# A change to a kernel

A Trainium2 kernel in raw Bass. Each change is traced through the code before it is run; then its result is given, and at the end why.

## The inputs

From the reference program:

~~~python
D_MODEL = 1024
BATCH = 1
SEQ = 256
DEPTH = 2
N_MIXERS = 2
N_RWKV_LAYERS = (DEPTH + 1) // 2
N_GMLP_LAYERS = DEPTH // 2
N_MEM = 256
RWKV_HEAD = 64
RWKV_HEADS = D_MODEL // RWKV_HEAD
LORA_DECAY = 64
LORA_AAA = 64
LORA_GATE = 160
GN_EPS = 64e-5
GMLP_CHUNK = 128
GMLP_WIDTH = 2 * D_MODEL
GMLP_GROUP_DIM = 128
GMLP_GROUPS = GMLP_WIDTH // GMLP_GROUP_DIM
XATTN_HEADS = 4
XATTN_HEAD_DIM = D_MODEL // XATTN_HEADS
D_FF = 2816
RMS_EPS = 1e-6
N_A_LAYERS = DEPTH // 2
N_B_LAYERS = DEPTH - N_A_LAYERS
A_HEADS = 8
A_KEY_DIM = 128
A_VAL_DIM = D_MODEL // A_HEADS
A_FORGET_DIM = A_HEADS * A_KEY_DIM
A_VAL_WIDTH = A_HEADS * A_VAL_DIM
A_IN_WIDTH = 2 * A_FORGET_DIM + 2 * A_VAL_WIDTH
A_CHUNK = 64
B_WINDOWS = (128, 512, 2048)
B_DILATIONS = (1, 4, 16)
B_GROUPS = 3
B_HEADS = 16
B_HEAD_DIM = D_MODEL // B_HEADS
B_QKV_WIDTH = B_GROUPS * B_HEADS * B_HEAD_DIM
B_BLOCK = 128
NUM_BUCKETS = 32
MAX_DISTANCE = 2048
EPS = 1e-6
_drawn_inputs = setup_inputs
def setup_inputs(seed=0):
    out = dict(first_inputs(seed))
    for name, value in second_inputs(seed + 1).items():
        if name != "x":
            out[name + "_2"] = value
    return out
def setup_inputs(seed=0):
    import zlib
    import numpy as np
    out = dict(_drawn_inputs(seed))
    spreads = {}
    factors = {'mem_norm': 4.624,
     'xattn_norm': 7.285,
     'rwkv_w1': 3.633,
     'rwkv_w2': 3.595,
     'rwkv_k_k': 2.846,
     'rwkv_ln_b': 6.795,
     'gmlp_v_norm': 5.664,
     'k_gain_2': 4.108,
     'b_q_gain_2': 3.857}
    for name, (base, spread) in spreads.items():
        noise = np.random.default_rng([zlib.crc32(name.encode()), seed]).standard_normal(out[name].shape)
        drawn = base * np.exp(spread * noise) if base else spread * noise
        out[name] = __import__('jax').numpy.asarray(drawn.astype(out[name].dtype))
    for name, factor in factors.items():
        out[name] = (out[name] * factor).astype(out[name].dtype)
    return out
~~~

## The kernel

This version passes the check below. Parts that the changes do not touch are left out, as marked.

~~~python
from contextlib import ExitStack
import math
import numpy as np
import concourse.bass as bass
from concourse import mybir
F32 = mybir.dt.float32
F32R = mybir.dt.float32r
I32 = mybir.dt.int32
ALU = mybir.AluOpType
ACT = mybir.ActivationFunctionType
AX = mybir.AxisListType
P = 128
T = 256
# ... lines 14 to 59 left out
def square_masks():
    r, c = np.arange(P)[:, None], np.arange(P)[None, :]
    same = r // CHUNK == c // CHUNK
    m = {"identity": r == c, "ones": r + c >= 0, "head_ones": same,
# ... lines 64 to 71 left out
def column_masks():
    low = (np.arange(P) < CHUNK).astype(np.float32)
    cols = [low, 1 - low, -low, low - 1, np.full(P, EPS), np.full(P, 64e-5), np.ones(P),
# ... lines 75 to 78 left out
MASKS = ["identity", "ones", "head_ones", "strict", "incl", "causal"] + [f"pair{lv}" for lv in range(7)] + ["pair0_lower", "reset"]
def bias_constants():
# ... lines 81 to 91 left out
    pick = np.kron(np.eye(GROUPS), np.ones((1, 16))).astype(np.float32)
    return table, pick
def plan(blocks):
    st = []
    for b in blocks:
# ... lines 97 to 106 left out
        elif b.startswith("xattn"):
            st.extend(Stage(f"{b}_{x}", NC, 1, 8) for x in "qo")
# ... lines 109 to 153 left out
class Resources:
    def __init__(self, nc, ctx, io, counts):
# ... lines 156 to 163 left out
        self.X = sb("X", [P, NC, T])
        self.R = sb("R", [P, T])
        self.STD = sb("STD", [P, T])
        self.SQSUM = sb("SQSUM", [P, T])
# ... lines 168 to 190 left out
        self.bank = [ctx.enter_context(nc.psum_tensor(f"bank{b}", [P, 512], F32)) for b in range(8)]
        self.ident, self.ones, self.head_ones = self.mask("identity"), self.mask("ones"), self.mask("head_ones")
# ... lines 193 to 200 left out
        self.ss_ready, self.std_ready, self.rstd_ready = sem("sumsq_ready"), sem("std_ready"), sem("rstd_ready")
# ... lines 202 to 207 left out
        self.x_loaded = [sem(f"x_half{h}_loaded") for h in range(2)]
# ... lines 209 to 223 left out
    def mask(self, name, n=1):
        i = MASKS.index(name)
        return self.masks[:, i, :] if n == 1 else self.masks[:, i:i + n, :]
    def v1(self, name, c):
        return self.vec[:, COL[name] + c:COL[name] + c + 1]
    def col(self, i):
        return self.cols[:, i:i + 1]
class Shared:
    def __init__(self, k, blocks):
        self.k, self.blocks = k, blocks
        self.stages, self.n_slabs, self.rows = plan(blocks)
        self.stage = {s.name: s for s in self.stages}
        self.split_n = {"act": 0, "dve": 0, "pe": 0}
        self.square_n = {"act": 0, "dve": 0, "pe": 0}
        self.norm_n = {"act": 0, "dve": 0, "pe": 0}
    def act_hi(self, act, s, q, width, turn):
        k, w = self.k, width * P
        if not width:
            return
        act.wait_ge(k.landed[q], 16 * (turn + 1))
        if not (isinstance(s, int) and s < RING):
            act.wait_ge(k.slab_used, s - (RING - 1))
        act.activation(k.hi[:, q, :w], k.raw[:, q, :w], ACT.Copy).then_inc(k.hi_ready, 1)
    def dve_lo(self, dve, s, q, width):
        k = self.k
        if not width:
            return
        w = width * P
        dve.wait_ge(k.hi_ready, s + 1)
        dve.tensor_tensor(k.lo[:, q, :w], k.raw[:, q, :w], k.hi[:, q, :w].bitcast(F32),
                          ALU.subtract).then_inc(k.lo_ready, 1)
    def sp_stage(self, sp, st):
        k = self.k
        src, w = (k.io["w8"], 8 * P) if st.width == 8 else (k.io["w11"], WIDE * P)
        def body(i, shift):
            for q in range(RING):
                s = st.base + RING * i + q
                if not (isinstance(s, int) and s < RING):
                    sp.wait_ge(k.lo_ready, s - (RING - 1))
                sp.dma_start(k.raw[:, q, :w], src[bass.ds(st.row + shift + RING * i + q, 1), :, :].rearrange(
                    "a p w -> p (a w)")).then_inc(k.landed[q], 16)
        if st.name == "gmlp_uv":
            half = st.iters // 2
            with sp.Fori(0, half) as i:
                body(i, RING * half)
            with sp.Fori(half, st.iters) as i:
                body(i, -RING * half)
            return
        first = 1 if st.base == 0 else 0
        if first:
            body(0, 0)
        if st.iters - first > 1:
            with sp.Fori(first, st.iters) as i:
                body(i, 0)
        elif st.iters > first:
            body(first, 0)
    def sp_slab(self, sp, q, row):
        k, w = self.k, 8 * P
        sp.dma_start(k.raw[:, q, :w], k.io["w8"][row:row + 1, :, :].rearrange("a p w -> p (a w)")).then_inc(k.landed[q], 16)
    def pe_slab(self, pe, s, bank, moving, ready=None, chunks=range(NC), first=True, whole=True, spare=3):
        k, q = self.k, s % RING
        pe.wait_ge(k.lo_ready, s + 1)
        pe.wait_ge(k.banks_freed, RING + s + 1 - spare)
        out = bank[:, :T]
        for kc in chunks:
            if ready:
                ready(kc)
            xh, xl = moving(kc)
            wh, wl = (w[:, q, kc * P:(kc + 1) * P] for w in (k.hi, k.lo))
            last = kc == NC - 1
            pe.matmul(out, wh, xh, start=first and kc == 0, stop=False)
            pe.matmul(out, wh, xl, start=False, stop=False)
# ... lines 296 to 301 stand in the diff
    def keys_lo(self, dve, c):
        k = self.k
        dve.wait_ge(k.kv_hi, c + 1)
        dve.scalar_tensor_tensor(k.Kl[:, c, :], k.X[:, c, :], k.v1("kv_norm", c), k.Kh[:, c, :].bitcast(F32),
                                 ALU.mult, ALU.subtract).then_inc(k.kv_lo, 1)
    def act_stage(self, act, st, follow=None, between=None):
        k = self.k
        def body(i, ahead):
            for q in range(RING):
                if follow:
                    follow(i, q)
                self.act_hi(act, st.base + RING * i + q + RING, q, ahead, st.base // RING + i + 1)
        run(act, st, body, between)
    def pe_stage(self, pe, st, moving, ready, between=None, after_first=None, late=False, rest=False, chunks_first=False, pair=False):
        k = self.k
        def first_pair(middle):
            for chunks in (range(st.width - 1), range(st.width - 1, st.width)):
                if chunks.start and middle:
                    middle()
                for q in range(2):
                    s, last = st.base + q, chunks.stop == st.width
                    if not last:
                        pe.wait_ge(k.lo_ready, s + 1)
                        pe.wait_ge(k.banks_freed, s + 1)
                    for kc in chunks:
                        ready(0, kc)
                        xh, xl = moving(0, kc)
                        wh, wl = (w[:, q, kc * P:(kc + 1) * P] for w in (k.hi, k.lo))
                        pe.matmul(k.bank[q][:, :T], wh, xh, start=kc == 0, stop=False)
                        pe.matmul(k.bank[q][:, :T], wh, xl, start=False, stop=False)
                        mm = pe.matmul(k.bank[q][:, :T], wl, xh, start=False, stop=last)
                    if last:
                        mm.then_inc(k.slab_used, 1)
        def body(i, skip=0):
            for q in range(skip, RING):
                s, kg = st.base + RING * i + q, q % st.per_tile
                pe.wait_ge(k.lo_ready, s + 1)
                if kg == 0:
                    pe.wait_ge(k.banks_freed, s + 1)
                out = k.bank[q - kg][:, :T]
                for kc in range(st.width):
                    if q < st.per_tile:
                        ready(kg, kc)
                    xh, xl = moving(kg, kc)
                    wh, wl = (w[:, q, kc * P:(kc + 1) * P] for w in (k.hi, k.lo))
                    first, last = kg == kc == 0, kg == st.per_tile - 1 and kc == st.width - 1
                    pe.matmul(out, wh, xh, start=first, stop=False)
                    pe.matmul(out, wh, xl, start=False, stop=False)
                    mm = pe.matmul(out, wl, xh, start=False, stop=last)
                mm.then_inc(k.slab_used, 1)
        def by_chunks():
            for kc in range(st.width):
                ready(0, kc)
                for q in range(RING):
                    if kc == 0:
                        pe.wait_ge(k.lo_ready, st.base + q + 1)
                        pe.wait_ge(k.banks_freed, st.base + q + 1)
                    xh, xl = moving(0, kc)
                    wh, wl = (w[:, q, kc * P:(kc + 1) * P] for w in (k.hi, k.lo))
                    pe.matmul(k.bank[q][:, :T], wh, xh, start=kc == 0, stop=False)
                    pe.matmul(k.bank[q][:, :T], wh, xl, start=False, stop=False)
                    mm = pe.matmul(k.bank[q][:, :T], wl, xh, start=False, stop=kc == st.width - 1)
                    if kc == st.width - 1:
                        mm.then_inc(k.slab_used, 1)
        if between:
            assert st.iters == 2
            body(0)
            between()
            body(1)
        elif chunks_first:
            by_chunks()
            with pe.Fori(1, st.iters) as i:
                body(i)
        elif rest:
            with pe.Fori(1, st.iters) as i:
                body(i)
        elif after_first:
            first_pair(None if late else after_first)
            if pair:
                return
# ... lines 382 to 387 stand in the diff
            with pe.Fori(0, st.iters) as i:
                body(i)
    def pe_first_stage(self, pe, st, late=False, pair=False):
        self.split_n["pe"] += NC
        self.pe_stage_h(pe, st, lambda: self.norm(pe, "pe"), late, pair=pair)
    def pe_stage_h(self, pe, st, after_first=None, late=False, rest=False, pair=False):
        k, n = self.k, self.split_n["pe"] - NC
        self.pe_stage(pe, st, lambda kg, kc: (k.Hh[:, kc, :], k.Hl[:, kc, :]),
                      lambda kg, kc: pe.wait_ge(k.h_lo, n + kc + 1), after_first=after_first, late=late, rest=rest, pair=pair)
    def dve_project(self, dve, st, dest, scaled=True, before=None, between=None):
        k = self.k
        if scaled:
            dve.wait_ge(k.rstd_ready, self.norm_n["dve"])
        def body(i, ahead):
            for q in range(RING):
                s = st.base + RING * i + q
                dve.wait_ge(k.slab_used, s + 1)
                if before:
                    before(i, q)
                if scaled:
                    ins = dve.tensor_tensor(dest(i, q), k.bank[q][:, :T], k.R[:], ALU.mult)
                else:
                    ins = dve.tensor_copy(dest(i, q), k.bank[q][:, :T])
                ins.then_inc(k.banks_freed, 1)
                self.dve_lo(dve, s + RING, q, ahead)
        run(dve, st, body, between)
    def prep(self, eng, e, src, gain, c, split=True, square=True, wait=None):
        k = self.k
        ns, nq = self.split_n[e] + c, self.square_n[e] + c
        if e == "act":
            if wait:
                wait(c)
            if split:
                eng.activation(k.Hh[:, c, :], src[:, c, :], ACT.Copy, scale=k.v1(gain, c)).then_inc(k.h_hi, 1)
            if square:
                if nq >= 2:
                    eng.wait_ge(k.sq_added, nq - 1)
                eng.activation(k.SQ[:, c % 2, :], src[:, c, :], ACT.Square).then_inc(k.sq_ready, 1)
        else:
            if split:
                eng.wait_ge(k.h_hi, ns + 1)
                eng.scalar_tensor_tensor(k.Hl[:, c, :], src[:, c, :], k.v1(gain, c),
                                         k.Hh[:, c, :].bitcast(F32), ALU.mult, ALU.subtract).then_inc(k.h_lo, 1)
            if square:
                eng.wait_ge(k.sq_ready, nq + 1)
                if c == 0:
                    if self.norm_n["dve"]:
                        eng.wait_ge(k.ss_ready, self.norm_n["dve"])
                    ins = eng.tensor_copy(k.SQSUM[:], k.SQ[:, 0, :])
                else:
                    eng.wait_ge(k.sq_added, nq)
                    ins = eng.tensor_tensor(k.SQSUM[:], k.SQSUM[:], k.SQ[:, c % 2, :], ALU.add)
                ins.then_inc(k.sq_added, 1)
    def prep_all(self, eng, e, src, gain, split=True, square=True, wait=None):
        for c in range(NC):
            self.prep(eng, e, src, gain, c, split, square, wait)
        self.prepped(e, split, square)
    def prepped(self, e, split=True, square=True):
        self.split_n[e] += NC * split
        self.square_n[e] += NC * square
    def act_resid(self, act, st, gain, keys=False):
        k, split = self.k, gain not in UNSPLIT
        for c in range(NC):
            s = st.base + c * st.per_tile
            if st.per_tile == 1:
                self.act_hi(act, s + RING, s % RING, st.width if s + RING < st.base + st.slabs else st.ahead, s // RING + 1)
            if gain:
                self.prep(act, "act", k.X, gain, c, split,
                          wait=lambda _: act.wait_ge(k.banks_freed, RING + s + st.per_tile))
            if keys and c:
                self.keys_hi(act, c - 1)
            for kg in range(st.per_tile if st.per_tile > 1 else 0):
                w = st.width if s + kg + RING < st.base + st.slabs else st.ahead
                self.act_hi(act, s + kg + RING, (s + kg) % RING, w, (s + kg) // RING + 1)
        if gain:
            self.prepped("act", split)
            act.preload_act_table(ACT.Sqrt)
    def dve_resid(self, dve, st, coef, gain, keys=False):
        k, split = self.k, gain not in UNSPLIT
        late = st.per_tile == 1
        def prepare(c):
            dve.wait_ge(k.banks_freed, RING + st.base + (c + 1) * st.per_tile)
            self.prep(dve, "dve", k.X, gain, c, split)
        for c in range(NC):
            s = st.base + c * st.per_tile
            dve.wait_ge(k.slab_used, s + st.per_tile)
            dve.scalar_tensor_tensor(k.X[:, c, :], k.bank[s % RING][:, :T], coef, k.X[:, c, :],
                                     ALU.mult, ALU.add).then_inc(k.banks_freed, st.per_tile)
            if gain and late and c:
                prepare(c - 1)
            if gain and (c == NC - 1 or not late):
                prepare(c)
            if keys and c:
                self.keys_lo(dve, c - 1)
            for kg in range(st.per_tile):
                w = st.width if s + kg + RING < st.base + st.slabs else st.ahead
                self.dve_lo(dve, s + kg + RING, (s + kg) % RING, w)
        if gain:
            self.prepped("dve", split)
    def norm(self, eng, e, then=None):
        k, n = self.k, self.norm_n[e]
        if e == "pe":
            self.square_n["pe"] += NC
            if not n:
                eng.wait_ge(k.masks_loaded, 16 * 2)
            eng.wait_ge(k.sq_added, self.square_n["pe"])
            eng.matmul(k.bank[4][:, :T], k.ones, k.SQSUM[:], start=True, stop=True).then_inc(k.ss_ready, 1)
        elif e == "act":
            eng.wait_ge(k.ss_ready, n + 1)
            if n:
                eng.wait_ge(k.rstd_ready, n)
            eng.activation(k.STD[:], k.bank[4][:, :T], ACT.Sqrt, bias=k.col(C_EPS), scale=1.0 / D).then_inc(k.std_ready, 1)
            if then:
                eng.preload_act_table(then)
        else:
            eng.wait_ge(k.std_ready, n + 1)
            eng.reciprocal(k.R[:], k.STD[:]).then_inc(k.rstd_ready, 1)
        self.norm_n[e] += 1
    def norm_exp(self, eng, e):
        k, n = self.k, self.norm_n[e]
        if e == "act":
            eng.wait_ge(k.ss_ready, n + 1)
            eng.activation(k.STD[:], k.bank[4][:, :T], ACT.Ln, bias=k.col(C_EPS), scale=1.0 / D).then_inc(k.std_ready, 1)
            eng.wait_ge(k.std_ready, n + 1)
            eng.activation(k.R[:], k.STD[:], ACT.Exp, scale=-0.5).then_inc(k.rstd_ready, 1)
        self.norm_n[e] += 1
class FeedForward:
    def __init__(self, sh, name, order, nxt, keys_next=False, keys_now=False):
        self.sh, self.k, self.n, self.next_gain = sh, sh.k, order, nxt
        self.keys_next, self.keys_now = keys_next, keys_now
# ... lines 518 to 523 stand in the diff
                    lambda kg, kc: (k.Ah[:, kg * WIDE + kc, :], k.Al[:, kg * WIDE + kc, :]),
                    lambda kg, kc: pe.wait_ge(k.al_ready, done + WIDE * kg + kc + 1))
    def act(self, act):
        sh, k, st = self.sh, self.k, self.st_in
        sh.norm(act, "act", ACT.Silu)
        if self.keys_now:
            sh.keys_hi(act, NC - 1)
        def body(i, ahead):
            for j in range(2):
                m, s = 2 * i + j, st.base + RING * i + 2 * j
                g = FC * self.n + m
                turn = st.base // RING + i + 1
                act.wait_ge(k.gate_scaled, g + 1)
                act.wait_ge(k.a_ready, g + 1)
                act.activation(k.sgate[:, j, :], k.gate[:, j, :], ACT.Silu).then_inc(k.silu_done, 1)
                sh.act_hi(act, s + RING, 2 * j, ahead, turn)
                sh.act_hi(act, s + 1 + RING, 2 * j + 1, ahead, turn)
                act.wait_ge(k.a_ready, g + 3)
                act.activation(k.Ah[:, bass.ds(m, 1), :].rearrange("p a t -> p (a t)"), k.act32[:, j, :],
                               ACT.Copy).then_inc(k.ah_ready, 1)
        run(act, st, body)
        sh.act_resid(act, self.st_out, self.next_gain, self.keys_next)
    def dve(self, dve):
        sh, k, st = self.sh, self.k, self.st_in
        sh.norm(dve, "dve")
        dve.wait_ge(k.rstd_ready, sh.norm_n["dve"])
        if self.keys_now:
            k.dve_done.done(dve.tensor_copy(k.RKV[:], k.R[:]), "kv.r")
            sh.keys_lo(dve, NC - 1)
        def body(i, ahead):
            for j in range(2):
                m, s = 2 * i + j, st.base + RING * i + 2 * j
                g = FC * self.n + m
                dve.wait_ge(k.slab_used, s + 1)
                dve.wait_ge(k.silu_done, g + 1)
                dve.tensor_tensor(k.gate[:, j, :], k.bank[2 * j][:, :T], k.R[:], ALU.mult).then_inc(k.gate_scaled, 1)
                sh.dve_lo(dve, s + RING, 2 * j, ahead)
                dve.wait_ge(k.slab_used, s + 2)
                dve.wait_ge(k.a_ready, g + 1)
                dve.tensor_tensor(k.up[:, j, :], k.bank[2 * j + 1][:, :T], k.R[:], ALU.mult).then_inc(k.banks_freed, 2)
                dve.wait_ge(k.silu_done, g + 3)
                dve.wait_ge(k.banks_freed, RING + s + 2)
                dve.wait_ge(k.al_ready, g + 1)
                dve.tensor_tensor(k.act32[:, j, :], k.sgate[:, j, :], k.up[:, j, :], ALU.mult).then_inc(k.a_ready, 1)
                sh.dve_lo(dve, s + 1 + RING, 2 * j + 1, ahead)
                dve.wait_ge(k.ah_ready, g + 1)
                dve.wait_ge(k.a_ready, g + 3)
                dve.tensor_tensor(k.Al[:, bass.ds(m, 1), :].rearrange("p a t -> p (a t)"), k.act32[:, j, :],
                                  k.Ah[:, bass.ds(m, 1), :].rearrange("p a t -> p (a t)").bitcast(F32),
                                  ALU.subtract).then_inc(k.al_ready, 1)
        run(dve, st, body)
        sh.dve_resid(dve, self.st_out, 0.5, self.next_gain, self.keys_next)
class Memory:
    def __init__(self, sh):
        self.sh, self.k, self.st = sh, sh.k, sh.stage["mem_kv"]
        k = sh.k
        self.M = k.at("mem_x", 88 * KB, [P, NC, T])
        self.VT = k.at("mem_vt", k.A0 + 8 * KB, [P, NC, T])
    def pe_half(self, pe, i):
        sh, k, n = self.sh, self.k, self.sh.split_n["pe"]
        s, half = i // 2, i % 2
        sh.pe_slab(pe, self.st.base + s, k.bank[s], lambda kc: (k.Hh[:, kc, :], k.Hl[:, kc, :]),
                   (lambda kc: pe.wait_ge(k.h_lo, n + kc + 1)) if s == 0 else None, chunks=range(4 * half, 4 * half + 4),
                   first=half == 0, whole=half == 1, spare=RING)
    def pe_rest(self, pe):
        sh = self.sh
        sh.split_n["pe"] += NC
        sh.pe_stage_h(pe, self.st, rest=True)
    def pe_values(self, pe):
# ... lines 593 to 599 left out
    def act_split(self, act, c):
        k = self.k
        self.sh.prep(act, "act", self.M, "mem_norm", c, wait=lambda _: act.wait_ge(k.mem_loaded, 16))
# ... lines 603 to 610 left out
        sh, k, st = self.sh, self.k, self.st
# ... lines 612 to 625 left out
class CrossAttention:
    HEADS, DH = 4, 256
    def __init__(self, sh, name, nxt):
        self.sh, self.k, self.name, self.next_gain = sh, sh.k, name, nxt
# ... lines 630 to 639 left out
        sh, k, n = self.sh, self.k, self.name
# ... lines 641 to 683 left out
        sh, k, n = self.sh, self.k, self.name
# ... lines 685 to 707 left out
    def dve(self, dve):
        sh, k, n = self.sh, self.k, self.name
        sh.norm(dve, "dve")
        sh.dve_project(dve, self.sq, lambda i, q: self.Q[:, bass.ds(RING * i + q, 1), :].rearrange("p a t -> p (a t)"))
        def maximum(h):
            k.pe_done.wait(dve, f"{n}.s{h}")
            src = k.bank[4 + h % 2][:].rearrange("p (b m) -> p b m", b=2)
            k.dve_done.done(dve.tensor_reduce(self.st[:, h, 0, :], src, AX.X, ALU.max), f"{n}.max{h}")
# ... lines 716 to 736 left out
class GatedMlp:
    G = 16
    def __init__(self, sh, name, nxt):
        self.sh, self.k, self.next_gain = sh, sh.k, nxt
# ... lines 741 to 756 left out
    def pe(self, pe):
        sh, k, G = self.sh, self.k, self.G
        sh.pe_first_stage(pe, self.uv, pair=True)
        def slab(s):
            sh.pe_slab(pe, self.uv.base + s, k.bank[s % RING], lambda kc: (k.Hh[:, kc, :], k.Hl[:, kc, :]), spare=RING)
        def square_sum():
            k.dve_done.wait(pe, f"g.add{G - 1}")
            pe.wait_ge(k.rstd_ready, sh.norm_n["pe"])
            k.pe_done.done(pe.matmul(k.bank[4][:, :T], k.ones, self.SS[:], start=True, stop=True), "g.ss")
# ... lines 766 to 799 left out
        sh, k, st, G = self.sh, self.k, self.uv, self.G
# ... lines 801 to 840 left out
            for b in self.PRODUCTS.get(u, ()):
                product(b)
        sh.act_resid(act, self.so, self.next_gain)
    PRODUCTS = {6 + b if b < 6 else 2 * b + 1: (b,) for b in range(8)}
    def dve(self, dve):
        sh, k, st, G = self.sh, self.k, self.uv, self.G
        sh.norm(dve, "dve")
        dve.wait_ge(k.rstd_ready, sh.norm_n["dve"])
        def slab(s):
            dve.wait_ge(k.slab_used, st.base + s + 1)
            dve.wait_ge(k.gelu_done, s + 1)
            dve.tensor_tensor(self.TMP[:, s % RING, :], k.bank[s % RING][:, :T], k.R[:], ALU.mult).then_inc(k.banks_freed, 1)
            sh.dve_lo(dve, st.base + s + RING, s % RING, 8)
        def add(s):
            k.act_done.wait(dve, f"g.sq{s}")
            if s:
                k.dve_done.wait(dve, f"g.add{s - 1}")
                ins = dve.tensor_tensor(self.SS[:], self.SS[:], self.SQ[:, s % 2, :], ALU.add)
            else:
                ins = dve.tensor_copy(self.SS[:], self.SQ[:, 0, :])
            k.dve_done.done(ins, f"g.add{s}")
        def scale(g):
            v = self.V[:, g, :]
            k.dve_done.done(dve.scalar_tensor_tensor(v, v, k.v1("v_norm", g), self.RV[:], ALU.mult, ALU.mult), f"g.vn{g}")
        def mixed(b):
            k.pe_done.wait(dve, f"g.sv{b}")
            ps = k.bank[(7, 4)[b % 2]][:].rearrange("p (g c t) -> p g c t", g=2, c=2)
            bs = self.BS[:, 2 * b:2 * b + 2, :].unsqueeze(2).broadcast_to([P, 2, 2, P])
            tmp = self.T2[:, b % 2, :, :].rearrange("p g (c t) -> p g c t", c=2)
            if b >= 2:
                k.dve_done.wait(dve, f"g.usv{b - 2}")
            k.dve_done.done(dve.tensor_tensor(tmp, ps, bs, ALU.add), f"g.sv{b}")
        def product(b):
            u = self.U[:, 2 * b:2 * b + 2, :]
            dve.wait_ge(k.gelu_done, RING + G + 2 * b + 2)
            k.dve_done.wait(dve, f"g.sv{b}")
            k.dve_done.done(dve.tensor_tensor(u, u, self.T2[:, b % 2, :, :], ALU.mult), f"g.usv{b}")
        def low(b):
            k.act_done.wait(dve, f"g.gh{b}")
            k.dve_done.done(dve.tensor_tensor(self.Gl[:, 2 * b:2 * b + 2, :], self.U[:, 2 * b:2 * b + 2, :],
                                              self.Gh[:, 2 * b:2 * b + 2, :].bitcast(F32), ALU.subtract), f"g.gl{b}")
        for s in range(G):
            slab(s)
            if s:
                add(s - 1)
            if s == 8:
                dve.wait_ge(k.mixer_loads, self.loads)
                k.dve_done.done(dve.tensor_tensor(self.WS[:], self.WS[:], bcast(k.mask("causal"), G), ALU.mult), "g.ws")
        add(G - 1)
        for u in range(G):
            slab(G + u)
            if u == 1:
                k.act_done.wait(dve, "g.std")
                k.dve_done.done(dve.reciprocal(self.RV[:], k.STD[:]), "g.r")
                k.dve_done.wait(dve, "g.r")
            if 0 <= u - 2 < 8:
                scale(2 * (u - 2))
                scale(2 * (u - 2) + 1)
            if 0 <= u - 6 < 8:
                mixed(u - 6)
            for b in self.PRODUCTS.get(u, ()):
                product(b)
            for b in self.PRODUCTS.get(u - 1, ()):
                low(b)
        low(7)
        sh.dve_resid(dve, self.so, 1.0, self.next_gain)
class FinalNorm:
    def __init__(self, sh, name, nxt):
# ... lines 909 to 914 stand in the diff
        self.sh.prep_all(act, "act", k.X, self.next_gain, wait=lambda c: act.wait_ge(k.x_scaled, c + 1))
    def dve(self, dve):
        k = self.k
        self.sh.norm(dve, "dve")
        dve.wait_ge(k.rstd_ready, self.sh.norm_n["dve"])
        for c in range(NC):
            dve.scalar_tensor_tensor(k.X[:, c, :], k.X[:, c, :], k.v1("final_norm", c), k.R[:],
                                     ALU.mult, ALU.mult).then_inc(k.x_scaled, 1)
        dve.wait_ge(k.x_scaled, NC)
        self.sh.prep_all(dve, "dve", k.X, self.next_gain)
class Hgrn2:
    H = 8
    def __init__(self, sh, name, nxt):
        self.sh, self.k, self.next_gain = sh, sh.k, nxt
        k, a = sh.k, sh.k.A0
        def big(n, offset, dt=F32):
            return k.at("h" + n, offset, [P, NC, T], dt)
        self.Q, self.CUM, self.K, self.V, self.G = (big(n, a + 8 * KB * j) for j, n in enumerate(("Q", "CUM", "K", "V", "G")))
        self.VT = k.at("hVT", a + 40 * KB, [P, 2, D])
        self.Y = big("Y", a + 48 * KB)
        self.LV = [big("LV0", a + 56 * KB), big("LV1", a + 64 * KB), big("LV2", 16 * KB)]
        self.S = k.at("hS", 24 * KB, [P, 2 * self.H, P])
        self.SX = k.at("hSX", 32 * KB, [P, self.H, P])
        self.S8 = k.at("hS8", 37 * KB, [self.H, T])
        self.C = k.at("hC", 36 * KB, [P, 8, NC])
        self.Oh, self.Ol = big("Oh", a + 8 * KB, F32R), big("Ol", a + 16 * KB, F32R)
        self.LEVELS = [6, 5, 4, 3, 2, 1, 0]
    def pe(self, pe):
        sh, k, H = self.sh, self.k, self.H
        sh.pe_first_stage(pe, sh.stage["hgrn_q"])
        for x in "fig":
            sh.pe_stage_h(pe, sh.stage[f"hgrn_{x}"])
        for b in range(4):
            pe.wait_ge(k.banks_freed, RING + sh.stage["hgrn_g"].base)
            if b == 0:
                pe.wait_ge(k.rstd_ready, sh.norm_n["pe"])
            for j in range(4):
                c, half = 2 * b + j // 2, j % 2
                ins = pe.transpose(k.bank[4 + b][:, j * P:(j + 1) * P], self.V[:, c, half * P:(half + 1) * P], k.ident)
            k.pe_done.done(ins, f"h.vt{b}")
        n = 0
        def gram(label, left, right, count):
            nonlocal n
            for b in range(count // 4):
                bank = 4 * (n % 2) + b
                if n >= 2:
                    k.dve_done.wait(pe, f"h.take{n - 2}.{b}")
                elif n == 1:
                    k.act_done.wait(pe, f"h.vt{b}")
                else:
                    pe.wait_ge(k.banks_freed, RING + sh.stage["hgrn_g"].base + NC)
                for j in range(4):
                    ins = pe.matmul(k.bank[bank][:, j * P:(j + 1) * P], left(4 * b + j), right(4 * b + j),
                                    start=True, stop=True)
                k.pe_done.done(ins, f"h.gram{n}.{b}")
            n += 1
        for lv in self.LEVELS:
            a = self.LV[n % 3]
            k.dve_done.wait(pe, f"h.lv{n}")
            half = lambda u: a[:, u // 2, (u % 2) * P:(u % 2 + 1) * P]
            gram(n, half, half, 2 * H)
        gram(n, lambda u: self.K[:, u // 2, (u % 2) * P:(u % 2 + 1) * P],
             lambda u: self.Q[:, u // 2, (u % 2) * P:(u % 2 + 1) * P], 2 * H)
        k.dve_done.wait(pe, f"h.lv{n}")
        a = self.LV[n % 3]
        gram(n, lambda u: a[:, u, :P], lambda u: a[:, u, P:], H)
        last = n - 1
        for b in range(4):
# ... lines 983 to 1013 left out
        sh, k, H = self.sh, self.k, self.H
# ... lines 1015 to 1066 left out
    def dve(self, dve):
        sh, k, H, C = self.sh, self.k, self.H, self.C
# ... lines 1069 to 1101 left out
        def take(n, name):
            for b in range(4):
                k.pe_done.wait(dve, f"h.gram{n}.{b}")
                ps = k.bank[4 * (n % 2) + b][:].rearrange("p (u t) -> p u t", u=4)
                out, m = self.S[:, 4 * b:4 * b + 4, :], bcast(k.mask(name), 4)
# ... lines 1107 to 1125 left out
        for h in range(H):
            for half in range(2):
                sl = slice(half * P, (half + 1) * P)
                k.dve_done.done(dve.tensor_tensor_scan(self.CUM[:, h, sl], k.ones, self.LV[1][:, h, sl], 0.0,
# ... lines 1130 to 1146 left out
        take(n, "identity")
# ... lines 1148 to 1174 left out
class Dilated:
    ORDER = tuple((x, g) for x in "kqv" for g in range(GROUPS))
    def __init__(self, sh, name, nxt):
        self.sh, self.k, self.next_gain = sh, sh.k, nxt
# ... lines 1179 to 1189 left out
        self.S = k.at("dS", a + 27 * KB, [P, 2, 9, P])
# ... lines 1191 to 1212 left out
        sh, k = self.sh, self.k
# ... lines 1214 to 1218 left out
    def pe(self, pe):
        sh, k = self.sh, self.k
# ... lines 1221 to 1253 left out
        moving = lambda kc: (self.Oh[:, kc, :], self.Ol[:, kc, :])
# ... lines 1255 to 1258 left out
        sh.pe_slab(pe, s, k.bank[0], moving, ready, chunks=range(last - 1), whole=False)
        self.pe_scores(pe, 2 * last + 1)
        sh.pe_slab(pe, s + 1, k.bank[1], moving, chunks=range(last - 1), whole=False)
        self.pe_output(pe, 2 * last)
        self.pe_heads(pe, last - 1)
        sh.pe_slab(pe, s + 2, k.bank[2], moving, chunks=range(last - 1), whole=False)
        k.dve_done.wait(pe, f"d.o{2 * last}")
        sh.pe_slab(pe, s + 3, k.bank[3], moving, chunks=range(last - 1), whole=False, spare=RING)
        self.pe_transposes(pe, 2 * last + 1)
        for m in range(4):
            sh.pe_slab(pe, s + m, k.bank[m], moving, ready, chunks=range(last - 1, last), first=False, whole=False, spare=RING)
        self.pe_output(pe, 2 * last + 1)
        self.pe_heads(pe, last)
        for m in range(4):
            sh.pe_slab(pe, s + m, k.bank[m], moving, ready, chunks=range(last, NC), first=False, spare=RING)
        for m in range(4, NC):
            sh.pe_slab(pe, s + m, k.bank[m % RING], moving, spare=RING)
# ... lines 1276 to 1355 left out
        sh, k = self.sh, self.k
# ... lines 1357 to 1457 left out
        sh, k = self.sh, self.k
# ... lines 1459 to 1529 left out
        k.dve_done.done(dve.reciprocal(self.st[:, 3, e, :], self.st[:, 2, e, :]), f"d.rs{u}")
        k.dve_done.wait(dve, f"d.rs{u}")
        k.pe_done.wait(dve, f"d.o{u}")
        for half in range(2):
            k.dve_done.done(dve.tensor_scalar(self.OS[u // 2 % 2][:, half, e * HEAD:(e + 1) * HEAD],
                                              self.bank_o(u)[:, half * HEAD:(half + 1) * HEAD],
                                              self.st[:, 3, e, half:half + 1], None, ALU.mult), f"d.o{u}")
    def dve_heads(self, dve, c):
        k = self.k
        k.act_done.wait(dve, f"d.oh{c}")
        k.dve_done.done(dve.tensor_tensor(self.out(self.Ol, c), self.turned(), self.out(self.Oh, c).bitcast(F32), ALU.subtract),
                        f"d.ol{c}")
class Rwkv7:
    DECAY = math.exp(-0.5)
    LEVELS = 5
    VALUE_BANKS = (0, 1, 0, 3, 2, 4, 6, 5)
    VALUES_IN = {-1: (0, 1, 2), 0: (3, 4, 5, 6, 7)}
    LOWS_IN = {-1: (0, 1, 2), 0: (3,), 6: (4, 5), 7: (6, 7)}
    def __init__(self, sh, name, nxt):
        self.sh, self.k, self.next_gain = sh, sh.k, nxt
        k = sh.k
        self.st = {x: sh.stage[f"rwkv_{x}"] for x in "rkvo"}
        def big(n, kb, dt=F32):
            return k.at("r" + n, kb * KB, [P, NC, T], dt)
        self.H, self.DX = big("H", 0), big("DX", 8)
        self.split = {"r": (big("Sah", 16, F32R), big("Sal", 24, F32R)), "v": (big("Sbh", 32, F32R), big("Sbl", 40, F32R))}
        self.split["k"] = self.split["r"]
        self.XR, self.XW, self.XA = big("XR", 64), big("XW", 80), big("XA", 48)
        self.XG, self.XK, self.XV = big("XG", 104), big("XK", 56), big("XV", 64)
        self.R, self.K, self.V, self.SIG, self.A, self.G = (big(n, kb) for n, kb in
            (("R", 72), ("K", 80), ("V", 48), ("SIG", 88), ("A", 96), ("G", 56)))
        self.W1 = k.at("rW1", 112 * KB, [P, NC, LORA_W])
        self.A1 = k.at("rA1", 114 * KB, [P, NC, LORA_A])
        self.G1 = k.at("rG1", 96 * KB, [P, NC, LORA_G])
        self.LT = k.at("rLT", 116 * KB, [P, T])
        self.LG = k.at("rLG", 112 * KB, [P, 2, T])
        self.W2 = k.at("rW2", 32 * KB, [P, D])
        self.A2 = k.at("rA2", 36 * KB, [P, D])
        self.G2 = k.at("rG2", 40 * KB, [P, 2, D])
        def chunk(n, kb, shape=(P, T)):
            return k.at("r" + n, int(kb * KB), list(shape))
        self.BK = chunk("BK", 0, (P, 2, 2, T))
        self.KN, self.SQ, self.SS, self.CS = (chunk(n, 4 + j) for j, n in enumerate(("KN", "SQ", "SS", "CS")))
        self.PPX = chunk("PPX", 8, (P, 4, CHUNK + 1))
        self.PI, self.TA, self.NA, self.API = (chunk(n, 9.25 + j) for j, n in enumerate(("PI", "TA", "NA", "API")))
        self.BP = chunk("BP", 118)
        self.OMA = chunk("OMA", 15, (P, NC))
        self.YC, self.RS, self.BV = (chunk(n, 69 + j) for j, n in enumerate(("YC", "RS", "BV")))
        self.AR = chunk("AR", 104, (P, 5, 2, 2, P))
        self.GT = chunk("GT", 114, (P, 2, CHUNK))
        self.Z = chunk("Z", 114.5, (P, 3, CHUNK))
        self.YSQ = chunk("YSQ", 115.25)
        s = 16
        self.LN = [k.at(f"rLN{z}", (s + 16 * z) * KB, [P, 2, 2, 2, P]) for z in range(2)]
        self.MQ = [k.at(f"rMQ{z}", (s + 16 * z + 4) * KB, [P, 2, 2, 2, P]) for z in range(2)]
        self.D = [k.at(f"rD{z}", (s + 16 * z + 8) * KB, [P, 4, CHUNK]) for z in range(2)]
        self.DT = [k.at(f"rDT{z}", (s + 16 * z + 9) * KB, [P, 4, CHUNK]) for z in range(2)]
        self.AX = [k.at(f"rAX{z}", (s + 16 * z + 10) * KB, [P, 2, 4, HEAD]) for z in range(2)]
        self.VT = [k.at(f"rVT{z}", (s + 16 * z + 12) * KB, [P, 2, P]) for z in range(2)]
        self.BKT = [k.at(f"rBKT{z}", (s + 16 * z + 13) * KB, [P, 3, 2, P]) for z in range(2)]
        self.E = [k.at(f"rE{lv}", (64 + lv) * KB, [P, 4, CHUNK]) for lv in range(self.LEVELS)]
        self.LOWC = chunk("LOWC", 116.5, (P, self.LEVELS, CHUNK // 2))
        self.DIAG = chunk("DIAG", 117.125, (P, 3, CHUNK))
        self.LOWER = k.at("rLOWER", 118 * KB, [P, self.LEVELS, 64])
        self.PT = k.at("rPT", 119 * KB + 256, [P, NC, 4])
        self.Oh, self.Ol = big("Oh", 72, F32R), big("Ol", 80, F32R)
        self.loads = k.loads_before + 16 * 8
        k.loads_before += 16 * 8
# ... lines 1598 to 1603 stand in the diff
                        lambda kg, kc: k.dve_done.wait(pe, f"r.rlo{kc}" if x == "r" else f"r.{x}lo"), between,
                        chunks_first=x == "r")
        project("r")
        pe.wait_ge(k.mixer_loads, self.loads)
        pe.wait_ge(k.rstd_ready, sh.norm_n["pe"])
        k.dve_done.wait(pe, "r.xw1")
        k.dve_done.wait(pe, "r.xa1")
        for c in range(NC):
            for i, (w, src) in enumerate(((self.W1, self.XW), (self.A1, self.XA))):
                ins = pe.matmul(k.bank[5][i * 64:(i + 1) * 64, :T], w[:, c, :], src[:, c, :], start=c == 0, stop=c == NC - 1,
                                skip_group_check=True)
        k.pe_done.done(ins, "r.l1wa")
        k.dve_done.wait(pe, "r.xg1")
        for x, bank, cols in (("g", 7, slice(0, 128)), ("h", 4, slice(128, 160))):
            n = cols.stop - cols.start
            for c in range(NC):
                ins = pe.matmul(k.bank[bank][:n, :T], self.G1[:, c, cols], self.XG[:, c, :], start=c == 0, stop=c == NC - 1)
            k.pe_done.done(ins, f"r.l1{x}")
        for pair in range(4):
            for i in range(2):
                n = 2 * pair + i
                if n == 0:
                    k.act_done.wait(pe, "r.ta")
                k.act_done.wait(pe, f"r.l2{n - 4}" if n >= 4 else "r.tg")
            for j in range(2):
                f = slice((2 * pair + j) * P, (2 * pair + j + 1) * P)
                for i, w in enumerate((self.W2, self.A2)):
                    r = slice(i * 64, (i + 1) * 64)
                    ins = pe.matmul(k.bank[4 + (2 * pair + i) % 4][:, j * T:(j + 1) * T], w[r, f], self.LT[r, :],
                                    start=True, stop=True)
                    if j:
                        k.pe_done.done(ins, f"r.l2{2 * pair + i}")
        for pair in range(4):
            n = 8 + pair
            k.act_done.wait(pe, f"r.l2{n - 4}")
            for j in range(2):
                out, f = k.bank[4 + pair][:, j * T:(j + 1) * T], slice((2 * pair + j) * P, (2 * pair + j + 1) * P)
                pe.matmul(out, self.G2[:, 0, f], self.LG[:, 0, :], start=True, stop=False)
                ins = pe.matmul(out, self.G2[:32, 1, f], self.LG[:32, 1, :], start=False, stop=True)
            k.pe_done.done(ins, f"r.l2{n}")
        k.dve_done.wait(pe, "r.klo")
        hi, lo = self.split["k"]
        for s in range(NC):
            sh.pe_slab(pe, st["k"].base + s, k.bank[s % RING], lambda kc: (hi[:, kc, :], lo[:, kc, :]), spare=RING)
            if s == RING - 1:
                self.pe_key_norm(pe, 0)
        for n in range(-1, NC + 2):
            self.pe_round(pe, n)
        sh.memory.pe_rest(pe)
        k.dve_done.wait(pe, f"r.yn{NC - 1}")
        sh.memory.pe_values(pe)
        sh.pe_stage(pe, st["o"], lambda kg, kc: (self.Oh[:, kc, :], self.Ol[:, kc, :]),
                    lambda kg, kc: k.dve_done.wait(pe, f"r.ol{kc}"))
    def pe_round(self, pe, n):
        steps = {}
        if 0 <= n < NC:
            steps.update(self.pe_invert(pe, n))
        if 0 <= n - 1 < NC:
            steps.update(self.pe_after(pe, n - 1))
        if 0 <= n + 1 < NC:
            steps.update(self.pe_before(pe, n + 1))
        if n + 2 < NC:
            steps["rb"] = lambda: self.pe_key_norm(pe, n + 2)
        if 0 <= n - 2 < NC:
            steps.update(self.pe_finish(pe, n - 2))
        if n >= NC:
            steps.update(self.pe_memory(pe, n))
        steps.update(self.pe_values(pe, n))
        first = ("v0", "rb", "g1", "l", "v1", "t1", "v2", "g2", "t2")
# ... lines 1673 to 1679 left out
    def pe_values(self, pe, n):
        k, sh, base = self.k, self.sh, self.st["v"].base
        hi, lo = self.split["v"]
        def part(s, half):
# ... lines 1684 to 1696 left out
            chunks = range(NC) if half is None else range(4 * half, 4 * half + 4)
# ... lines 1698 to 1705 left out
        k, sh, c = self.k, self.sh, NC - 1
# ... lines 1707 to 1955 left out
        sh, k, st = self.sh, self.k, self.st
# ... lines 1957 to 2050 left out
        after, before, pre, post = 0 <= a < NC, 0 <= b < NC, p < NC, 0 <= o < NC
# ... lines 2052 to 2116 left out
    def dve(self, dve):
        sh, k, st = self.sh, self.k, self.st
# ... lines 2119 to 2129 left out
        def hidden(c):
            d(dve.scalar_tensor_tensor(self.H[:, c, :], k.X[:, c, :], k.v1("mix_norm0", c), k.R[:], ALU.mult, ALU.mult), f"r.h{c}")
# ... lines 2132 to 2226 left out
        bank, out = (s % RING, self.K) if x == "k" else (self.VALUE_BANKS[s], self.V)
# ... lines 2228 to 2230 left out
    def dve_keys(self, dve, p):
        k = self.k
        def scan():
            if p:
                k.act_done.wait(dve, f"r.pinv{p - 1}")
            for half in range(2):
                sl = slice(half * P, (half + 1) * P)
                k.dve_done.done(dve.tensor_tensor_scan(self.CS[:, sl], k.mask("reset"), self.SIG[:, p, sl], 0.0, ALU.mult, ALU.add),
# ... lines 2239 to 2269 left out
    def dve_before(self, dve, c):
# ... lines 2271 to 2277 left out
        def gram(kind, e, bank):
            def step():
# ... lines 2280 to 2283 left out
                m = k.mask("strict", 2).rearrange("p k t -> p (k t)")
# ... lines 2285 to 2343 left out
    def pool(self, pool):
        sh, k, st = self.sh, self.k, self.st
# ... lines 2346 to 2353 left out
        for i in range(2):
            r = self.rows(i)
            d(pool.tensor_copy(self.LOWC[r], self.LOWER[r, :, i * 32:(i + 1) * 32]), "r.diag")
            for j, name in enumerate(("pair0", "pair0_lower", "identity")):
# ... lines 2358 to 2422 left out
def program(nc, io, blocks, counts):
    with ExitStack() as ctx:
        k = Resources(nc, ctx, io, counts)
        sh = Shared(k, blocks)
# ... lines 2427 to 2429 left out
        sh.memory = memory
# ... lines 2431 to 2434 left out
        def _(sp):
            for half in range(2):
                sl = slice(NC // 2 * half, NC // 2 * (half + 1))
                sp.dma_start(k.X[:, sl, :], io["x"][:, sl, :]).then_inc(k.x_loaded[half], 16)
# ... lines 2439 to 2448 left out
            for c in range(0, NC, 2):
                sp.dma_start(io["out"][:, c:c + 2, :], k.X[:, c:c + 2, :]).then_inc(k.out_stored, 16)
            sp.wait_ge(k.out_stored, 16 * (NC // 2))
        @block.gpsimd
        def _(pool):
# ... lines 2454 to 2457 left out
        def _(act):
# ... lines 2459 to 2467 left out
            for c in range(NC):
                act.wait_ge(k.x_loaded[c // (NC // 2)], 16)
                sh.prep(act, "act", k.X, first, c, square=False)
# ... lines 2471 to 2473 left out
            sh.prep_all(act, "act", k.X, first, split=False)
# ... lines 2475 to 2477 left out
        def _(dve):
# ... lines 2479 to 2488 left out
            for c in range(NC):
                dve.wait_ge(k.x_loaded[c // (NC // 2)], 16)
                sh.prep(dve, "dve", k.X, first, c, square=False)
# ... lines 2492 to 2494 left out
            sh.prep_all(dve, "dve", k.X, first, split=False)
# ... lines 2496 to 2498 left out
        def _(pe):
# ... lines 2500 to 2507 left out
def slabs(w, group, tiles=None):
    k, n = w.shape
    s = w.reshape(k // (P * group), group, P, n // P, P).transpose(3, 0, 2, 1, 4)
    if tiles is not None:
        s = s[tiles]
    return s.reshape(-1, P, group * P)
def lay_out(a, blocks):
# ... lines 2515 to 2529 left out
    out = {
        "vec": np.concatenate([column(v[n]) for n, _ in VECTORS], 1),
# ... lines 2532 to 2580 left out
def kernel(**inputs):
# ... lines 2582 to 2585 left out
    for _ in range(2):
# ... lines 2587 to 2592 left out
~~~

## The check

Each version is built for the chip and then run in the instruction-level simulator with its race detector on. The run must end, and the outputs must be finite and agree with the reference within bounds. A version can fail by a data race, a semaphore race, a deadlock, NaN or inf, wrong values, a read of memory that it has not written, or a refusal by the build. The simulator fills memory that was never written with NaN and refuses most reads of bytes that still belong to an earlier tile. The race detector takes semaphore waits and drains, with what follows from them, as order. Queue order serves between TensorE's matmuls and transposes, except in the row-tile case below; on another engine it does not order a compute instruction's write after an earlier compute instruction's read, whatever the distance. It also counts as data races, when nothing orders them, two engines on one PSUM bank and 32-partition quadrant, reads included; two matmuls from different row tiles of one tiling mode into one bank and quadrant; and two Pool instructions in which different Q7 cores both read or both write the same 16 partitions, the cores being counted from each operand's start partition. A wait on an engine's compute instruction covers its earlier compute instructions. Most reads of SBUF or PSUM bytes last written under another tensor's name are refused, padding included.

## Change 1, to the kernel above

~~~diff
--- before.py
+++ after.py
@@ -296,6 +296,9 @@
             mm = pe.matmul(out, wl, xh, start=False, stop=last)
         if whole:
             mm.then_inc(k.slab_used, 1)
+    def pe_keep_awake(self, pe, n, weights, moving):
+        for _ in range(n):
+            pe.matmul(self.k.bank[5][:, :T], weights, moving, start=True, stop=True)
     def keys_hi(self, act, c):
         k = self.k
         act.activation(k.Kh[:, c, :], k.X[:, c, :], ACT.Copy, scale=k.v1("kv_norm", c)).then_inc(k.kv_hi, 1)
@@ -382,6 +385,7 @@
             body(0, 2)
             if late:
                 after_first()
+                self.pe_keep_awake(pe, 9, k.ones, k.X[:, 0, :])
             with pe.Fori(1, st.iters) as i:
                 body(i)
         else:
@@ -518,6 +522,9 @@
         self.st_in, self.st_out = sh.stage[f"ffn_in{name[3]}"], sh.stage[f"ffn_out{name[3]}"]
     def pe(self, pe):
         sh, k = self.sh, self.k
+        if self.n == 0:
+            pe.wait_ge(k.x_loaded[0], 16)
+            sh.pe_keep_awake(pe, 5, k.X[:, 0, :P], k.X[:, 1, :])
         sh.pe_first_stage(pe, self.st_in, late=self.n == 0)
         done = 2 + FC * self.n
         sh.pe_stage(pe, self.st_out,
@@ -909,6 +916,7 @@
         self.sh, self.k, self.next_gain = sh, sh.k, nxt
     def pe(self, pe):
         self.sh.norm(pe, "pe")
+        self.sh.pe_keep_awake(pe, 13, self.k.ones, self.k.SQSUM[:])
     def act(self, act):
         k = self.k
         self.sh.norm(act, "act")
@@ -1598,6 +1606,7 @@
     def pe(self, pe):
         sh, k, st = self.sh, self.k, self.st
         sh.norm(pe, "pe")
+        sh.pe_keep_awake(pe, 16, k.ones, k.SQSUM[:])
         def project(x, between=None):
             hi, lo = self.split[x]
             sh.pe_stage(pe, st[x], lambda kg, kc: (hi[:, kc, :], lo[:, kc, :]),
~~~

### Trace

1. The diff by hunk:
 - New helper `pe_keep_awake`: n matmuls into `bank[5][:, :T]`, `start=True, stop=True`, no semaphore increment.
 - `pe_stage`, late branch: 9 of them after `after_first()`, reading `k.ones` and `X[:, 0, :]`.
 - `FeedForward.pe`, n == 0: a wait on `x_loaded[0]` for 16, then 5 reading `X[:, 0, :P]` and `X[:, 1, :]`.
 - `FinalNorm.pe`: 13 after the norm, reading `k.ones` and `SQSUM`.
 - `Rwkv7.pe`: 16 after the norm, reading `k.ones` and `SQSUM`.

2. Operands of the helper. The output is 128 x 256 fp32, 1 KiB per partition, half of a 2 KiB bank. The stationary operand is [128, 128] and the moving one [128, 256]. `norm` already forms `matmul(k.bank[4][:, :T], k.ones, k.SQSUM[:], ...)` with the same shapes and dtypes. Each repeat overwrites its own output; nothing accumulates and nothing reads the result, so no value changes. These shapes are legal.

3. FFN opening: are the bytes of X there? The SP loop loads `X[:, sl, :]` with half 0 covering chunks 0 to 3 and adds 16 to `x_loaded[0]`. PE waits for 16, the full DMA count, and reads chunks 0 and 1. Could a later write to X overtake? In `dve_resid`, the write to `X[:, c, :]` follows `wait_ge(k.slab_used, s + st.per_tile)` on an output-stage slab, incremented by PE matmuls issued much later. The Trainium skill's TensorE page states that matmuls complete in program order, so that wait covers the 5 reads. This site is closed.

4. Late branch. `first_pair(None)`, then `body(0, 2)`, then `after_first()`, which is `norm(pe)`: on first use it waits `masks_loaded` for 32, then `sq_added`. So `k.ones` is present if this is the first PE norm, and `X[:, 0, :]` was awaited in step 3. The next X write is again the `dve_resid` of step 3, behind later PE increments. Closed.

5. Bank 5 against other engines. Feed-forward stages use banks 0 to 3 and the norm bank 4. In Rwkv7 the next printed use is the `r.l1wa` matmuls, on PE itself, and their readers would wait on a PE instruction after the dummies. Before FinalNorm, the attention users of bank 5 precede output stages whose `banks_freed` waits PE takes. The left-out act and dve lines prevent a full list, but no printed conflict appears.

6. FinalNorm: who next writes `SQSUM`, and what holds that write back? PE issues the norm matmul with `.then_inc(k.ss_ready, 1)`, then 13 matmuls that read `SQSUM` with no increment. Let the norm count before it be n; `ss_ready` reaches n + 1 before the first dummy finishes. ACT waits `ss_ready` n + 1, writes STD, adds `std_ready`. DVE waits `std_ready` n + 1, writes R, waits `rstd_ready`, scales X in 8 instructions adding `x_scaled`, then runs `prep_all`.

7. In that `prep_all` at c == 0, DVE waits `h_hi` (ACT), `sq_ready` (ACT), then `wait_ge(k.ss_ready, self.norm_n["dve"])`, which is n + 1, and runs `tensor_copy(k.SQSUM[:], k.SQ[:, 0, :])`. ACT's own part waits on `x_scaled` and `sq_added`, both from DVE. Does any of these imply dummy 13, or even dummy 1? `ss_ready` n + 1 comes from the norm matmul, and a completion covers earlier instructions only. The next PE increments are in the following stage, which awaits `h_lo`; no wait before the copy names one. The write is thus unordered after 13 reads of the same 1 KiB per partition.

8. Could distance in time excuse it? ACT's square root, the reciprocal, eight X scalings and the first prep lie between, but the detector takes only semaphores and drains as order. The reads and the copy sit on different engines, so queue order does not help.

9. Rwkv7: 16 reads of `SQSUM` follow the same pattern. The next writer is a later prep, probably the memory split, whose position on DVE lies in left-out lines. If it follows a `slab_used` wait of the `r` projection it is ordered; otherwise it is a second instance.

10. Weighing: steps 2 to 5 show nothing that hangs, misreads unwritten memory or alters values. The fault of step 7 holds on every schedule: PE reads of `SQSUM` in FinalNorm against DVE's overwrite, guarded only by an increment issued before the reads. A data-race report is to be expected.

Verdict before the run: it fails with a data race (chance of passing: 4 in 100).

### Result

The version failed with a data race.

~~~text
RaceCondition: Single-core race (core 0)
WRITE(SQSUM) without proper synchronization with prior op READ(SQSUM) which is PE instruction #11254, but this WRITE is only synchronized with PE instructions through #11241.
Prior Instruction I-17513 :  PE Matmult out=[dt.float32@bank5_set:[[512, 128], [1, 256]]] in=[dt.float32@SQSUM_set:[[256, 128], [1, 256]], dt.float32@masks_set+128:[[1920, 128], [1, 128]]] start_tensor_calc=True stop_tensor_calc=True tile_size=(128, 128) tile_position=(0, 0) 
Current Instruction I-8452 : DVE TensorCopy wait:S[sumsq_ready]>=10 out=[dt.float32@SQSUM_set:[[256, 128], [1, 256]]] in=[dt.float32@SQ_set:[[512, 128], [1, 256]]]  update:S[square_added]++1
~~~

## Trying a fix

Step 7 found this fault. Norm matmul #11241 carries `ss_ready`; the 13 FinalNorm dummies end at #11254, whose `SQSUM` read DVE I-8452 overwrites after `sumsq_ready` >= 10. Constant mask operands need no later wait; `Rwkv7.pe` repeats the pattern and gets the same cure.

~~~diff
--- before.py
+++ after.py
@@ -917,5 +917,5 @@
     def pe(self, pe):
         self.sh.norm(pe, "pe")
-        self.sh.pe_keep_awake(pe, 13, self.k.ones, self.k.SQSUM[:])
+        self.sh.pe_keep_awake(pe, 13, self.k.ones, self.k.mask("ones", 2).rearrange("p k t -> p (k t)"))
     def act(self, act):
         k = self.k
@@ -1607,5 +1607,5 @@
         sh, k, st = self.sh, self.k, self.st
         sh.norm(pe, "pe")
-        sh.pe_keep_awake(pe, 16, k.ones, k.SQSUM[:])
+        sh.pe_keep_awake(pe, 16, k.ones, k.mask("ones", 2).rearrange("p k t -> p (k t)"))
         def project(x, between=None):
             hi, lo = self.split[x]
~~~

The two adjacent masks `ones` and `head_ones` give a contiguous 256-column fp32 operand, and PE waited for the masks in its first norm. Nothing printed rewrites them, so no later write meets the dummy reads. All matmul counts stay. The remaining risk is a conflict on bank 5 with a left-out ACT or DVE access, which the first report could have hidden; the printed order makes that unlikely. Chance of passing: 88 in 100.

The patched version passed the check.

The pass confirms that the reported race is gone and that no bank 5 conflict was hidden behind it in the simulator; the patched version was not run on a chip. This cures the fault by removing the late `SQSUM` reads. It adds no wait and keeps all 13 and 16 matmuls in place. The `Rwkv7` hunk was not tested alone, so the run does not prove that its old reads raced.

## Why change 1 failed

The deciding rule comes from the check and the message: a wait on an engine's compute instruction covers that instruction and the engine's earlier compute instructions, not later reads. In the passing kernel the norm matmul was the last reader of `SQSUM` before DVE's next copy into it, so the wait on `ss_ready` sufficed.

On a chip a torn read would only change the dummy product in `bank[5]`, which no printed line reads before a `start=True` matmul overwrites it. By the code, only the checker objects (not run on a chip).

The trace in hindsight. Step 7 decided it: "`ss_ready` n + 1 comes from the norm matmul, and a completion covers earlier instructions only".

Step 5 rested on left-out ACT and DVE lines for bank 5; step 2's claim that nothing reads the result shares that gap. The simulator pass shows no bank 5 conflict in the dummies, all of which the patched version keeps. Step 9's possible second instance in `Rwkv7` rested on a left-out position; the patched version does not have it, since those 16 matmuls no longer read `SQSUM`. Steps 3 and 4, which find the reads of X ordered, hold: the patched version keeps those reads and passes.

To carry over. When extra reads of a shared buffer are put after the instruction that increments its release semaphore, check what the next writer waits on; an increment issued before the reads does not cover them.
